# A change to a kernel

A Trainium2 kernel in raw Bass for eight cores. Each change is traced through the code before it is run; then its result is given, and at the end why.

## The inputs

From the reference program:

~~~python
D_MODEL = 1024
BATCH = 2
SEQ = 8192
DEPTH = 1
MLA_HEADS = 8
MLA_Q_LORA = 256
MLA_KV_LORA = 128
MLA_NOPE_DIM = 64
MLA_ROPE_DIM = 32
MLA_V_DIM = 64
FOX_HEADS = 8
FOX_HEAD_DIM = 64
D_FF = 4 * D_MODEL
Q_BLOCK = 128
ROPE_THETA = 10000.0
NORM_EPS = 1e-6
MAX_POS_OFFSET = 1024
FORGET_BIAS_LO = 1.0
FORGET_BIAS_HI = 6.0
IN_SPLITS = (MLA_Q_LORA, MLA_KV_LORA, MLA_ROPE_DIM,
             FOX_HEADS * FOX_HEAD_DIM, FOX_HEADS * FOX_HEAD_DIM, FOX_HEADS * FOX_HEAD_DIM,
             FOX_HEADS, D_MODEL, D_MODEL)
D_IN = sum(IN_SPLITS)
FORGET_COL_START = sum(IN_SPLITS[:6])
kernel_name = "hybrid_mla_fox_gated_block"
def setup_inputs(seed: int = 0) -> dict:
    key = jax.random.key(seed)
    ks = jax.random.split(key, 20)
    L = DEPTH
    def w(k, shape, fan_in):
        return jax.random.normal(k, shape, jnp.float32) * fan_in ** -0.5
    def gain(k, shape):
        return 1.0 + 0.05 * jax.random.normal(k, shape, jnp.float32)
    x = jax.random.normal(ks[0], (BATCH, SEQ, D_MODEL), jnp.float32)
    offset = jax.random.randint(ks[1], (BATCH, 1), 0, MAX_POS_OFFSET, dtype=jnp.int32)
    positions = (offset + jnp.arange(SEQ, dtype=jnp.int32)[None, :]).astype(jnp.int32)
    b_in = 0.02 * jax.random.normal(ks[2], (L, D_IN), jnp.float32)
    forget_bias = jnp.linspace(FORGET_BIAS_LO, FORGET_BIAS_HI, FOX_HEADS, dtype=jnp.float32)
    b_in = b_in.at[:, FORGET_COL_START:FORGET_COL_START + FOX_HEADS].add(forget_bias)
    return {
        "x": x,
        "positions": positions,
        "ln_pre_mix": gain(ks[3], (L, D_MODEL)),
        "ln_post_mix": gain(ks[4], (L, D_MODEL)),
        "ln_pre_mlp": gain(ks[5], (L, D_MODEL)),
        "ln_post_mlp": gain(ks[6], (L, D_MODEL)),
        "w_in": w(ks[7], (L, D_MODEL, D_IN), D_MODEL),
        "b_in": b_in,
        "q_a_norm": gain(ks[8], (L, MLA_Q_LORA)),
        "w_uq": w(ks[9], (L, MLA_Q_LORA, MLA_HEADS * (MLA_NOPE_DIM + MLA_ROPE_DIM)), MLA_Q_LORA),
        "kv_a_norm": gain(ks[10], (L, MLA_KV_LORA)),
        "w_uk": w(ks[11], (L, MLA_KV_LORA, MLA_HEADS * MLA_NOPE_DIM), MLA_KV_LORA),
        "w_uv": w(ks[12], (L, MLA_KV_LORA, MLA_HEADS * MLA_V_DIM), MLA_KV_LORA),
        "w_o_mla": w(ks[13], (L, MLA_HEADS * MLA_V_DIM, D_MODEL), MLA_HEADS * MLA_V_DIM),
        "w_o_fox": w(ks[14], (L, FOX_HEADS * FOX_HEAD_DIM, D_MODEL), FOX_HEADS * FOX_HEAD_DIM),
        "w_out": w(ks[15], (L, D_MODEL, D_MODEL), D_MODEL),
        "w_ff1": w(ks[16], (L, D_MODEL, D_FF), D_MODEL),
        "w_ff2": w(ks[17], (L, D_FF, D_MODEL), D_FF),
    }
~~~

## The kernel

This version passes the check below. Parts that the changes do not touch are left out, as marked.

~~~python
# ... lines 1 to 3 stand in the diff
import ml_dtypes
import concourse.bass as bass
import concourse.mybir as mybir
from concourse.bass_utils import run_bass_kernel_spmd
F32 = mybir.dt.float32
BF16 = mybir.dt.bfloat16
I32 = mybir.dt.int32
AF = mybir.ActivationFunctionType
ALU = mybir.AluOpType
S = 8192
# ... lines 14 to 21 left out
ENGINES = ("pe", "act", "dve", "pool", "sp")
NKV, NVV, NQ, NPT, LAG = 3, 2, 3, 4, 2
STEPS = {"identf": 2, "vones": 2, "consts": 5, "norm_st": 3, "ck_rs": 2, "flog_a": 2, "flog_act": 2, "flog_b": 6,
         "fcum_ev": 4, "ropek": 2, "cq_st": 3, "qrope": 2, "W_st": 3, "h2_st": 3, "y_st": 2, "rope0": 6, "ropetab": 6,
         "gate_act": lambda k, h: 1 if k in (0, 3) else 3, "y_add": lambda j, t: 2 if (j, t) == (3, 3) else 1}
RING = {
# ... lines 28 to 36 left out
TRANSFERS = {"rowt_ld": 5, "pos_ld": 3, "bckr_ld": 2, "o_st": 2, "ot_ld": 3, "ones_st": 8, "gbcB_ld": 2, "kt_ld": 2, "wukv_ld": 2,
             "q_ld": lambda u: 1 if u // 2 % 8 < 4 else 2, "out_st": lambda j, t: 2 if (j, t) == (3, 3) else 1}
SHARED = {
    "setup_pool": ("identf", "onesm", "vones", "ones_rows", "ropetab"), "setup_dve": ("consts", "posf", "rope0", "colb_ev"), "sines": ("sin0", "sin_tab"),
    "emptied": ("tr_ev", "kproj_ev", "krotT_ev", "ukproj_ev", "uvproj_ev", "qfox_ev", "qfull_ev", "qT_ev", "h2T_ev"),
    "log_forget": ("flog_a", "flog_b"), "latents": ("ckn", "cqn"), "forget_split": ("fcum_ev", "fT_ev"), "forget_mm": ("fcum", "fT"),
    "x1_h2": ("W_mul", "h2_mul"), "latentsT": ("cknT", "cqT"), "latentsT_ev": ("cknT_ev", "cqT_ev"), "latent_rstd": ("ck_rs", "cq_st"),
# ... lines 44 to 60 stand in the diff
    if q < j:
        banks = [[(b, 0, 512, False)] for b in range(16 * q, 16 * q + 16)]
    else:
# ... lines 64 to 70 left out
GROUPS = []
for n_, (j_, pr_, q_, a_) in enumerate(PIECES):
    gs_ = piece_groups(j_, q_)
    for i_, b_ in enumerate(gs_):
# ... lines 75 to 81 left out
PIECES_TO = [sum(PIECES_OF[:j]) for j in range(5)]
def make_plan():
    P = Plan()
# ... lines 85 to 100 stand in the diff
    P.on("sp", 0, "gbcA_ld")
    for n in range(1, 4):
        P.on("sp", 0, "x_ld", n)
    P.on("sp", 0, "mask_ld")
    P.on("pool", 1, "wC_ld")
    for task in ("pos_ld", "rowt_ld", "bckr_ld", "tri_ld"):
# ... lines 107 to 109 left out
    for task in ("wfv_ld", "wukv_ld"):
# ... lines 111 to 174 left out
    def own(p, t):
# ... lines 176 to 204 left out
        for hf in range(2):
# ... lines 206 to 230 left out
    def pool_now(*task):
        return lambda: P.on("pool", 0, *task)
    def ones_rows():
# ... lines 234 to 239 left out
        for _ in range(n):
# ... lines 241 to 276 left out
    yl, marks = [], []
    qst = [q_steps(k) for k in range(4)]
    for p in range(16):
        mine = [(0.0, lambda t=t, p=p: own(p, t)) for t in range(4)]
# ... lines 281 to 284 left out
        end = qs[-1]
# ... lines 286 to 299 left out
    def load_piece(n):
        j, pr, q, a = PIECES[n]
        lag = max(0.0, earliest[0] - P.now)
# ... lines 303 to 307 left out
    def loads_upto(n, lim):
        while loaded[0] <= n and loaded[0] < lim:
            load_piece(loaded[0])
            loaded[0] += 1
    flying = []
# ... lines 313 to 319 stand in the diff
            P.on("dve", 250, "o_ev", u)
            P.on("sp", 1200, "o_st", u)
# ... lines 322 to 328 stand in the diff
            pv()
    def x_steps(j):
        return [(2 * sum(b[2] for bank in G[4] for b in bank) / 2.4, lambda g=g: x_step(g)) for g, G in enumerate(GROUPS) if G[0] == j]
    def merge(xs, ys, end=0.97, after_y=None):
        tx, ty = sum(c for c, _ in xs), sum(c for c, _ in ys)
        i = k = 0
        dx, dy = 0.0, 0.0
        while i < len(xs) or k < len(ys):
            if k == len(ys) and after_y is not None:
                after_y()
                after_y = None
            fx = 2.0 if i >= len(xs) else dx / (end * tx)
            fy = 3.0 if k >= len(ys) else dy / ty
            if fy <= fx:
                dy += ys[k][0]
                ys[k][1]()
                k += 1
            else:
                dx += xs[i][0]
                xs[i][1]()
                i += 1
    for _, step in yl[:marks[0]]:
        step()
    banks["list"] = [0, 1]
    early[0] = False
# ... lines 354 to 364 left out
    def load_ot(j, i):
        lag = 1500 if (j, i) == (3, 7) else 0
# ... lines 367 to 382 left out
        for hf in range(2):
# ... lines 384 to 396 left out
    def ot_steps(j):
        return [(0.4, lambda i=i: load_ot(j, i)) for i in range(8)]
    def post_steps(j):
        out = [(0.0, lambda: load_sg(j, 0)), (0.0, lambda: load_sg(j, 1))]
        out += [(1.9, lambda oc=oc: Yp(j, oc)) for oc in range(8)]
        for t in range(4):
# ... lines 403 to 425 stand in the diff
    xs3 = x_steps(3)
    n_p = len(xs3) // 8
    merge(xs3[:n_p * 7], ps, end=0.97)
    for k, (_, step) in enumerate(xs3[n_p * 7:]):
        step()
        if k % 3 == 2 and k >= 6 and len(ot3) > 1:
            ot3.pop(0)[1]()
    while flying:
        pv()
    for g in (len(GROUPS) - 2, len(GROUPS) - 1):
# ... lines 436 to 442 stand in the diff
        banks["list"], banks["i"] = lst, cnt[0]
# ... lines 444 to 450 stand in the diff
    P.on("sp", 0, "gbcC_ld")
    for kc in range(32):
        P.on("sp", 0, "w2_ld", kc)
    for j in range(4):
        if j:
            for oc in range(32):
                FF1(j, oc, "pool" if oc % 2 else "dve")
        if j + 1 < 4:
            P.on("sp", 0, "h2_ld", j + 1)
        P.on("sp", 0, "x1_ld", j, 0)
        for t in range(4):
# ... lines 462 to 468 stand in the diff
            for hf in range(2):
                P.on("dve", 1800, "FF2_ev", j, t, hf)
            P.on("dve" if (j, t) == (3, 3) else "pool", 3500, "y_add", j, t)
            P.on("sp", 6000, "out_st", j, t)
    return P, ybank, first_users
class Marks:
    def __init__(self, orders):
        count, self.of, homes = {}, {}, {}
        for eng, order in orders.items():
            for task in order:
                homes.setdefault(SEM_OF.get(task[0], task[0]), set()).add(eng)
        for eng, order in orders.items():
            for task in order:
                name, ix = task[0], task[1:]
                sem, by = SEM_OF.get(name, name), STEPS.get(name, 1)
                if callable(by):
                    by = by(*ix)
                if is_dma(name):
                    sem = f"{name}{RING[name](*ix)}" if name in RING else name
                    by = TRANSFERS.get(name, 1)
                    by = 16 * (by(*ix) if callable(by) else by)
                elif len(homes[sem]) > 1:
                    sem = f"{sem}_{eng}"
                count[sem] = count.get(sem, 0) + by
                self.of[task] = (sem, count[sem])
        self.final = count
class Engine:
# ... lines 496 to 510 stand in the diff
        return nc.dram_tensor(name, list(shape), dt, kind="Internal")
    xb_h = din("xb", [S, D])
    xo_h = din("xo", [NOWN, D])
# ... lines 514 to 558 left out
    xb, xo, outp = xb_h.ap(), xo_h.ap(), out_h.ap()
    def bcast_rows(h, off, n):
        return bass.AP(h, off, [[0, 128], [1, n]])
    es0, esX, esY, esM, esP, esR, esT = [contextlib.ExitStack() for _ in range(7)]
# ... lines 563 to 577 stand in the diff
        SP = [es0.enter_context(nc.psum_tensor(f"sp{k}", [128, 1024], F32)) for k in range(2)]
        OA = [es0.enter_context(nc.psum_tensor(f"oa{k}", [128, 512], F32)) for k in range(2)]
        YB = [es0.enter_context(nc.psum_tensor(f"yb{k}", [128, 512], F32)) for k in range(2)]
# ... lines 581 to 589 left out
        identf = sb(es0, "identf", [128, 128], F32)
# ... lines 591 to 621 left out
        posf = sb(esY, "posf", [128, 80], F32)
        rc = sb(esY, "rc", [128, 64], F32)
        triU = sb(esY, "triU", [128, 128], F32)
        onesm = sb(esY, "onesm", [128, 128], F32)
# ... lines 626 to 629 left out
        vst = sb(esY, "vst", [128, 4, 520], BF16)
        vmst = sb(esY, "vmst", [128, 4, 520], BF16)
        ckr = sb(esY, "ckr", [128, 4, 168], F32)
        ckn = sb(esY, "ckn", [128, 4, 128], BF16)
# ... lines 634 to 647 left out
        cqn = sb(esY, "cqn", [128, 4, 256], BF16)
# ... lines 649 to 658 left out
        Y_TASKS = ("norm_st", "norm_mul", "tr", "tr_ev", "ckr", "ckr_ev", "ck_sq", "ck_rs", "ckn", "flog_a", "flog_act", "flog_b", "ropek",
# ... lines 660 to 667 left out
        otm = sb(esP, "otm", [128, 2, 4, 512], BF16)
# ... lines 669 to 674 left out
        xo_t = sb(esP, "xo_t", [128, D], F32)
# ... lines 676 to 712 left out
        def st_y(t):
            return stat[:, 48 + 4 * (t % 2):52 + 4 * (t % 2)]
        GATE_ORDER = [(k, h) for k in (1, 2, 3, 0) for h in range(8)]
# ... lines 716 to 723 stand in the diff
            def mm8(out, lhsT, rhs, task):
                for fc in range(8):
# ... lines 726 to 731 stand in the diff
                if name == "colb":
                    pe.wait_ge(*done("rowt_ld"))
                    pe.wait_ge(*done("identf"))
                    e.matmul(yf(*task)[:, 0:NROW], lhsT=bass.AP(qtmp, 0, [[512, NROW], [1, 128]]), rhs=identf[0:NROW, 0:NROW], start=True, stop=True).then_inc(*signal(*task))
                elif name == "tr":
                    n, = ix
                    pe.wait_ge(*done("norm_mul", n))
                    pe.wait_ge(*done("consts"))
# ... lines 740 to 742 left out
                elif name == "ckr":
                    p, t = ix
                    pe.wait_ge(*done("tr_ev", 4 * p + t))
                    pe.wait_ge(*done("wC_ld"))
                    mm8(yf(*task)[:, 0:168], lambda fc: hT[:, p % 2, fc, t * 128:(t + 1) * 128], lambda fc: wC[:, fc, :], task)
                elif name == "kproj":
                    p, m = ix
                    for t in range(4):
                        pe.wait_ge(*done("tr_ev", 4 * p + t))
                    pe.wait_ge(*done("wfk_ld", m))
                    mm8(yf(*task), lambda fc: wfk[:, m, fc, :], lambda fc: hT[:, p % 2, fc, :], task)
                elif name == "vproj":
                    p, t = ix
                    pe.wait_ge(*done("tr_ev", 4 * p + t))
# ... lines 757 to 812 left out
                elif name == "qfull":
                    k, t, hf = ix
# ... lines 815 to 835 left out
                elif name == "qk":
                    g, = ix
                    j, pr, q, a, grp, first, last, n = GROUPS[g]
# ... lines 839 to 861 left out
                elif name == "pv":
                    g, = ix
                    j, pr, q, a, grp, first, last, n = GROUPS[g]
# ... lines 865 to 884 left out
                elif name == "W":
                    j, t, hf = ix
# ... lines 887 to 900 left out
                elif name == "FF2":
                    j, t, hf = ix
# ... lines 903 to 909 left out
        def evacuate(eng, e, task):
# ... lines 911 to 952 left out
            elif name == "qfull_ev":
                k, t, hf = ix
                if 4 * k + t:
                    eng.wait_ge(*done("qrope", *prev4(k, t, 1)))
                    eng.wait_ge(*done("qb_cp", *prev4(k, t, 1)))
                if t == 0 and k >= 2:
                    eng.wait_ge(*done("gate_act", k - 1, 7))
                dst, src = qf[:, hf * 384:(hf + 1) * 384], yf(*mm)[:, 0:384]
            elif name == "qT_ev":
                k, t = ix
                if 4 * k + t:
                    eng.wait_ge(*done("qm_st", *prev4(k, t, 1)))
                dst, src = qmst[:], yh(*mm)[0:96, :].rearrange("p (h t) -> p h t", h=8)
            elif name == "h2T_ev":
                j, t = ix
                if j:
                    eng.wait_ge(*done("H2_st", j - 1))
# ... lines 970 to 972 left out
            elif e is nc.scalar:
                i = e.activation(out=dst, in_=src, func=AF.Copy)
            elif bias is not None:
                i = e.tensor_scalar(out=dst, in0=src, scalar1=bias, scalar2=None, op0=ALU.add)
# ... lines 977 to 984 stand in the diff
                e.activation(out=st[:, 3:4], in_=st[:, 0:1], func=AF.Ln, scale=1.0 / n_feat, bias=cst[:, 0:1]).then_inc(*signal(*task))
# ... lines 986 to 991 stand in the diff
                    e.dma_start(out=posi[:, 64:80], in_=poso_h.ap()).then_inc(*signal(*task))
                    e.dma_start(out=rc[:], in_=ropec_h.ap()).then_inc(*signal(*task))
                elif name == "rowt_ld":
                    for r0, C_, h_, off in colv.values():
# ... lines 996 to 1001 left out
                elif name == "bfv_ld":
                    act.wait_ge(*done("x_ld", 3))
# ... lines 1004 to 1006 left out
                elif name == "sin0":
                    act.wait_ge(*done("rope0"))
                    e.activation(out=csb[:, 0], in_=csb[:, 0], func=AF.Sin).then_inc(*signal(*task))
                elif name == "sin_tab":
                    act.wait_ge(*done("ropetab", 3))
                    e.activation(out=tabs, in_=tabs, func=AF.Sin).then_inc(*signal(*task))
                elif name == "norm_st":
                    n, = ix
                    act.wait_ge(*done("x_ld", n))
# ... lines 1016 to 1066 left out
                elif name == "exp":
                    g, = ix
                    grp, pr = GROUPS[g][4], GROUPS[g][1]
# ... lines 1070 to 1083 left out
                elif name == "h2_st":
                    j, t = ix
                    act.wait_ge(*done("W_add", j, t))
# ... lines 1087 to 1091 left out
                elif name == "FF1_ev":
                    j, oc = ix
                    act.wait_ge(*done("FF1", j, oc))
                    if 32 * j + oc >= 2:
                        act.wait_ge(*done("sq", *divmod(32 * j + oc - 2, 32)))
                    e.activation(out=rl[:, oc % 2, :], in_=yf("FF1", j, oc), func=AF.Relu).then_inc(*signal(*task))
                elif name == "y_sq":
                    j, t, hf = ix
                    act.wait_ge(*done("FF2", j, t, hf))
                    if hf == 0 and 4 * j + t >= 2:
                        act.wait_ge(*done("FF2_ev", *prev4(j, t, 2), 1))
                    e.activation(out=junk2[:, hf * 512:(hf + 1) * 512], in_=yf("FF2", j, t, hf), func=AF.Square,
                                 accum_out=st_y(t)[:, hf:hf + 1]).then_inc(*signal(*task))
                elif name == "y_st":
                    j, t = ix
                    act.wait_ge(*done("y_sum", j, t))
# ... lines 1108 to 1116 stand in the diff
                    e.memset(cst[:, 0:1], EPS)
                    e.memset(cst[:, 1:2], 1.0).then_inc(*signal(*task))
                    e.tensor_copy(out=ident[:], in_=identf[:]).then_inc(*signal(*task))
                    e.tensor_copy(out=IE[:, 0:128], in_=identf[:]).then_inc(*signal(*task))
                    e.tensor_scalar(out=IE[:, 128:160], in0=identf[:, 0:32], scalar1=-1.0, scalar2=None, op0=ALU.mult).then_inc(*signal(*task))
                    e.memset(Rt[:], 0.0).then_inc(*signal(*task))
                elif name == "posf":
                    dve.wait_ge(*done("pos_ld"))
                    e.tensor_copy(out=posf[:], in_=posi[:]).then_inc(*signal(*task))
# ... lines 1126 to 1128 left out
                elif name == "rope0":
                    dve.wait_ge(*done("posf"))
                    rope_angles(e, dve, csb[:, 0].rearrange("p n f -> p (n f)"), big[:, 4096:5120].bitcast(F32), 0, task)
                elif name == "norm_mul":
                    n, = ix
                    dve.wait_ge(*done("norm_st", n))
                    dve.wait_ge(*done("gbcA_ld"))
# ... lines 1136 to 1260 left out
                elif name == "gate_ev":
                    k, gi = ix
                    hf = gi % 2
# ... lines 1264 to 1285 left out
                elif name == "rden":
                    j, i_ = ix
                    dve.wait_ge(*done("den_ld", j, i_))
                    e.reciprocal(out=den[:, i_, :], in_=den[:, i_, :]).then_inc(*signal(*task))
                elif name == "otm":
                    j, i_ = ix
# ... lines 1292 to 1302 left out
                elif name == "W_ev":
                    j, t, hf = ix
# ... lines 1305 to 1327 left out
                elif name == "FF2_ev":
                    j, t, hf = ix
# ... lines 1330 to 1333 left out
                    e.scalar_tensor_tensor(out=yo[:, t % 2, hf * 512:(hf + 1) * 512], in0=yf("FF2", j, t, hf), scalar=st_y(t)[:, 2:3],
                                           in1=gbcC[:, hf * 512:(hf + 1) * 512], op0=ALU.mult, op1=ALU.mult).then_inc(*signal(*task))
# ... lines 1336 to 1344 left out
        def rope_angles(e, eng, dst, kq, n0, task):
# ... lines 1346 to 1348 left out
            eng.wait_ge(*done(*task, left=5))
            e.tensor_tensor(out=a3, in0=a3, in1=bass.AP(rc, 32, [[64, 128], [0, 16], [1, 32]]), op=ALU.add).then_inc(*signal(*task))
            eng.wait_ge(*done(*task, left=4))
            e.tensor_scalar(out=kq, in0=dst, scalar1=float(1.0 / (2 * PI)), scalar2=MAGIC, op0=ALU.mult, op1=ALU.add).then_inc(*signal(*task))
            eng.wait_ge(*done(*task, left=3))
            e.tensor_scalar(out=kq, in0=kq, scalar1=-MAGIC, scalar2=float(-2 * PI), op0=ALU.add, op1=ALU.mult).then_inc(*signal(*task))
            eng.wait_ge(*done(*task, left=2))
            e.tensor_tensor(out=dst, in0=dst, in1=kq, op=ALU.add).then_inc(*signal(*task))
            eng.wait_ge(*done(*task, left=1))
            e.tensor_scalar(out=dst, in0=dst, scalar1=-PI, scalar2=PI, op0=ALU.max, op1=ALU.min).then_inc(*signal(*task))
        def square(e, eng, task):
            j, oc = task[1:]
            eng.wait_ge(*done("FF1_ev", j, oc))
            if j:
                eng.wait_ge(*done("FF2", j - 1, 3, 1))
            else:
# ... lines 1365 to 1373 stand in the diff
                    pool.wait_ge(*done(*task, left=1))
                    e.affine_select(out=identf[:], in_=identf[:], pattern=[[-1, 128]], compare_op=ALU.not_equal, fill=1.0, base=0,
                                    channel_multiplier=1).then_inc(*signal(*task))
                elif name == "onesm":
                    e.memset(onesm[:], 1.0).then_inc(*signal(*task))
# ... lines 1379 to 1385 left out
                elif name == "wfk_ld":
                    m, = ix
                    if m:
                        pool.wait_ge(*done("x_ld", m))
# ... lines 1390 to 1407 left out
                elif name == "wo_ld":
                    i_, = ix
# ... lines 1410 to 1413 left out
                elif name == "wout_ld":
                    kc, = ix
# ... lines 1416 to 1418 left out
                elif name == "ff1_ld":
                    kc, = ix
# ... lines 1421 to 1423 left out
                elif name == "ff2_cast":
                    i_, = ix
# ... lines 1426 to 1465 left out
                elif name == "qb_cp":
                    k, t = ix
                    pool.wait_ge(*done("qfull_ev", k, t, 0))
                    pool.wait_ge(*done("qfull_ev", k, t, 1))
# ... lines 1470 to 1473 left out
                elif name == "mg":
                    j, oc = ix
                    pool.wait_ge(*done("Y_ev", j, oc, 1))
# ... lines 1477 to 1479 left out
                elif name == "W_add":
                    j, t = ix
                    pool.wait_ge(*done("W_mul", j, t))
                    pool.wait_ge(*done("xo_ld", j, t))
# ... lines 1484 to 1486 left out
                elif name == "y_add":
                    j, t = ix
                    pool.wait_ge(*done("FF2_ev", j, t, 1))
                    pool.wait_ge(*done("x1_ld", j, t))
# ... lines 1491 to 1499 stand in the diff
                    if n >= 4:
                        sp.wait_ge(*done("norm_mul", n - 4))
                    e.dma_start(out=xt[:, n % 4, :], in_=xb[n * 128:(n + 1) * 128, :]).then_inc(*signal(*task))
                elif name == "gbcA_ld":
# ... lines 1504 to 1506 left out
                elif name == "tab_st":
                    k, = ix
                    sp.wait_ge(*done("sin_tab"))
                    e.dma_start(out=TAB[k], in_=tabs[:, k * 512:(k + 1) * 512]).then_inc(*signal(*task))
                elif name == "rope_ld":
                    k, = ix
                    sp.wait_ge(*done("tab_st", 3))
                    if k >= 2:
                        sp.wait_ge(*done("ropek", 4 * k - 5))
                    e.dma_start(out=csb[:, k % 2].rearrange("p n f -> p (n f)"), in_=TAB[k - 1]).then_inc(*signal(*task))
                elif name == "ropeo_ld":
                    sp.wait_ge(*done("tab_st", 3))
                    e.dma_start(out=cso[:].rearrange("p n f -> p (n f)"), in_=TAB[3]).then_inc(*signal(*task))
                elif name == "ones_st":
                    sp.wait_ge(*done("ones_rows"))
# ... lines 1522 to 1593 left out
                elif name == "kt_ld":
                    n, = ix
                    j, pr, q, a = PIECES[n]
                    h, s, cols = 2 * (pr % 4) + a, n % NKV, slice(q * 2048, (q + 1) * 2048)
# ... lines 1598 to 1606 left out
                    else:
# ... lines 1608 to 1611 left out
                        e.dma_start(out=KT[0:64, s, :], in_=KTf[h * 64:(h + 1) * 64, cols]).then_inc(*signal(*task))
                        e.dma_start(out=KT[64:70, s, :], in_=bass.AP(KFX, h * S + q * 2048, [[8 * S, 6], [1, 2048]])).then_inc(*signal(*task))
                elif name == "vv_ld":
                    i_, = ix
                    j, pr, q, a = PIECES[2 * i_]
                    if i_ >= NVV:
                        sp.wait_ge(*done("pv", GROUP_END[2 * (i_ - NVV) + 1]))
                    sp.wait_ge(*done("vm_st" if pr < 4 else "vf_st", 4 * q + 3))
                    e.dma_start(out=VV[:, i_ % NVV, :], in_=(Vm if pr < 4 else Vf)[pr % 4, :, q * 2080:(q + 1) * 2080]).then_inc(*signal(*task))
                elif name == "o_st":
                    u, = ix
                    j, mixer, h = u // 16, u // 8 % 2, u % 8
                    sp.wait_ge(*done("o_ev", u))
                    e.dma_start(out=OT[mixer, h * 64:(h + 1) * 64, j * 512:(j + 1) * 512], in_=osb[0:64, u % 2, :]).then_inc(*signal(*task))
                    e.dma_start(out=DEN.ap()[j, u % 16:u % 16 + 1, :], in_=osb[64:65, u % 2, :]).then_inc(*signal(*task))
                elif name == "gbcB_ld":
                    for sem, value in final(*Y_TASKS):
                        sp.wait_ge(sem, value)
                    e.dma_start(out=gbcB[:, 0, :], in_=bcast_rows(g_post_mix_h, 0, D)).then_inc(*signal(*task))
                    e.dma_start(out=gbcB[:, 1, :], in_=bcast_rows(g_pre_mlp_h, 0, D)).then_inc(*signal(*task))
                elif name == "den_ld":
                    j, i_ = ix
                    for sem, value in final(*Y_TASKS):
                        sp.wait_ge(sem, value)
# ... lines 1636 to 1647 stand in the diff
                    n = 8 * j + i_
                    if n >= 2:
                        sp.wait_ge(*done("otm", *divmod(n - 2, 8)))
                    sp.wait_ge(*done("rdn_st", j, i_))
                    e.dma_start(out=otu[:, i_ % 2, :], in_=OT[i_ // 4, i_ % 4 * 128:(i_ % 4 + 1) * 128, j * 512:(j + 1) * 512]).then_inc(*signal(*task))
                    for hh in range(2):
                        e.dma_start(out=rbc[64 * hh:64 * hh + 64, i_ % 2, :], in_=bass.AP(RDN, (2 * n + hh) * 512, [[0, 64], [1, 512]])).then_inc(*signal(*task))
                elif name == "sg_ld":
                    j, oc = ix
                    for sem, value in final(*Y_TASKS):
                        sp.wait_ge(sem, value)
                    if 8 * j + oc >= 2:
                        sp.wait_ge(*done("Y_ev", *divmod(8 * j + oc - 2, 8), 1))
                    e.dma_start(out=sgt[:, oc % 2], in_=SG[:, oc, :, j * 512:(j + 1) * 512].rearrange("m p x -> p m x")).then_inc(*signal(*task))
                elif name == "xo_ld":
                    j, t = ix
                    if 4 * j + t:
                        sp.wait_ge(*done("W_add", *prev4(j, t, 1)))
                    r0 = j * 512 + t * 128
                    e.dma_start(out=xo_t[:], in_=xo[r0:r0 + 128, :]).then_inc(*signal(*task))
                elif name == "x1_st":
                    j, t = ix
                    r0 = j * 512 + t * 128
                    sp.wait_ge(*done("W_add", j, t))
                    e.dma_start(out=X1[r0:r0 + 128, :], in_=x1t[:, t % 2, :]).then_inc(*signal(*task))
                elif name == "H2_st":
                    j, = ix
                    for t in range(4):
                        sp.wait_ge(*done("h2T_ev", j, t))
                    e.dma_start(out=H2T[j].rearrange("p (c t) -> p c t", c=8), in_=h2st[:]).then_inc(*signal(*task))
                elif name == "h2_ld":
                    j, = ix
                    sp.wait_ge(*done("H2_st", j))
                    if j:
                        sp.wait_ge(*done("FF1", j - 1, 31))
                    e.dma_start(out=h2T[:], in_=H2T[j].rearrange("p (c t) -> p c t", c=8)).then_inc(*signal(*task))
                elif name == "gbcC_ld":
                    for sem, value in final(*P_TASKS):
                        sp.wait_ge(sem, value)
                    e.dma_start(out=gbcC[:], in_=bcast_rows(g_post_mlp_h, 0, D)).then_inc(*signal(*task))
                elif name == "w2_ld":
                    kc, = ix
                    sp.wait_ge(*done("ff2_cast", 31))
# ... lines 1691 to 1694 left out
                    else:
                        for sem, value in final(*P_TASKS):
                            sp.wait_ge(sem, value)
                    e.dma_start(out=w2(kc), in_=FF2b[:, kc * D:(kc + 1) * D]).then_inc(*signal(*task))
                elif name == "x1_ld":
                    j, t = ix
                    for sem, value in final(*P_TASKS):
                        sp.wait_ge(sem, value)
                    r0 = j * 512 + t * 128
                    sp.wait_ge(*done("x1_st", j, t))
                    if 4 * j + t >= 2:
                        sp.wait_ge(*done("y_add", *prev4(j, t, 2)))
                    e.dma_start(out=x1l[:, t % 2, :], in_=X1[r0:r0 + 128, :]).then_inc(*signal(*task))
                elif name == "out_st":
                    j, t = ix
                    r0 = j * 512 + t * 128
                    if (j, t) == (3, 3):
                        for hf in range(2):
                            hs = slice(hf * 512, (hf + 1) * 512)
                            sp.wait_ge(*done("y_add", j, t, left=1 - hf))
                            e.dma_start(out=outp[r0:r0 + 128, hs], in_=yo[:, t % 2, hs]).then_inc(*signal(*task))
                    else:
                        sp.wait_ge(*done("y_add", j, t))
# ... lines 1718 to 1742 stand in the diff
    return np.concatenate([own, np.setdiff1d(np.arange(128), own)])
def _host_consts(g):
    q = 32 * g + np.arange(32)
# ... lines 1746 to 1805 left out
~~~

## The check

Each version is built for the chip and then run in the instruction-level simulator with its race detector on. The run must end, and the outputs must be finite and agree with the reference within bounds. A version can fail by a data race, a semaphore race, a deadlock, NaN or inf, wrong values, a read of memory that it has not written, or a refusal by the build. The simulator fills memory that was never written with NaN and refuses most reads of bytes that still belong to an earlier tile. The race detector takes semaphore waits and drains, with what follows from them, as order. Queue order serves between TensorE's matmuls and transposes, except in the row-tile case below; on another engine it does not order a compute instruction's write after an earlier compute instruction's read, whatever the distance. It also counts as data races, when nothing orders them, two engines on one PSUM bank and 32-partition quadrant, reads included; two matmuls from different row tiles of one tiling mode into one bank and quadrant; and two Pool instructions in which different Q7 cores both read or both write the same 16 partitions, the cores being counted from each operand's start partition. A wait on an engine's compute instruction covers its earlier compute instructions. Most reads of SBUF or PSUM bytes last written under another tensor's name are refused, padding included.

## Change 1, to the kernel above

~~~diff
--- before.py
+++ after.py
@@ -1,3 +1,4 @@
+import collections
 import contextlib
 import itertools
 import numpy as np
@@ -44,17 +45,104 @@
     "rstd": ("W_st", "h2_st", "y_st"), "up_mm": ("ukproj", "uvproj"),
 }
 SEM_OF = {name: sem for sem, names in SHARED.items() for name in names}
+NS = {"identf": 500, "consts": 1500, "onesm": 250, "vones": 3800, "ones_rows": 1800, "posf": 300, "rope0": 5000, "ropetab": 8000, "sin0": 2000, "sin_tab": 3300,
+      "colb_ev": 300, "norm_st": 1750, "norm_mul": 1280, "ckr_ev": 330, "ck_sq": 500, "ck_rs": 650, "ckn": 1400, "flog_a": 550, "flog_act": 700,
+      "flog_b": 1900, "ropek": 2500, "vproj_ev": 693, "cknT_ev": 480, "fcum_ev": 1000, "fT_ev": 610, "own": 411, "cq_ev": 420, "cq_st": 1250, "cqn": 351,
+      "cqT_ev": 690, "qrope": 2200, "qb_cp": 710, "gate_ev": 751, "gate_fin": 694, "o_ev": 683, "rden": 203, "otm": 745, "Y_ev": 690, "mg": 1264,
+      "W_ev": 690, "W_st": 1800, "W_mul": 1283, "W_add": 2408, "h2_st": 1800, "h2_mul": 1283, "FF1_ev": 597, "y_sq": 790, "y_sum": 160, "y_st": 650,
+      "FF2_ev": 746, "tr_ev": 690, "kproj_ev": 750, "krotT_ev": 412, "ukproj_ev": 686, "uvproj_ev": 687, "qfox_ev": 750, "qfull_ev": 552, "qT_ev": 690,
+      "h2T_ev": 690, "gate_act": lambda k, h: 1050 if k in (0, 3) else 3500, "exp": lambda g: 130 + 0.87 * sum(b[2] for bank in GROUPS[g][4] for b in bank)}
+NS_ACT = {"tr_ev": 1020, "kproj_ev": 690, "krotT_ev": 590, "ukproj_ev": 600, "uvproj_ev": 600, "qfox_ev": 680, "qfull_ev": 492, "qT_ev": 1020, "h2T_ev": 1020}
+KB = {"x_ld": 512, "gbcA_ld": 512, "mask_ld": 16, "pos_ld": 80, "rowt_ld": 16, "bckr_ld": 80, "tri_ld": 64, "wC_ld": 672, "wfk_ld": 512, "wfv_ld": 2048, "wukv_ld": 512,
+      "bfv_ld": 256, "bcq_ld": 128, "wcq_ld": 1024, "wfq_ld": 512, "wuq_ld": 768, "wg_ld": 512, "wo_ld": 512, "wout_ld": 512, "ff1_ld": 2048, "ff2_cast": 768,
+      "kf_st": 128, "ku_st": 128, "vf_st": 520, "vm_st": 520, "kr_st": 32, "kfx_st": 24, "qfx_st": 24, "qf_st": 128, "qm_st": 192, "sg_st": 256, "ho_st": 1024,
+      "ho_ld": 1024, "tab_st": 256, "rope_ld": 256, "ropeo_ld": 256, "ones_st": 200, "kt_ld": 384, "vv_ld": 520, "q_ld": 96, "o_st": 130, "den_ld": 4, "rdn_st": 4,
+      "ot_ld": 512, "sg_ld": 256, "gbcB_ld": 1024, "xo_ld": 512, "x1_st": 512, "H2_st": 1024, "h2_ld": 1024, "gbcC_ld": 512, "w2_ld": 256, "x1_ld": 512, "out_st": 512}
 class Plan:
     def __init__(self):
         self.now = 0.0
-        self.tasks = {e: [] for e in ENGINES}
-    def pe(self, cost, *task):
-        self.tasks["pe"].append((self.now, len(self.tasks["pe"]), task))
+        self.tasks = []
+    def pe(self, cost, *task, stream="y"):
+        self.tasks.append((self.now, "pe " + stream, task, cost))
         self.now += cost
     def on(self, eng, lag, *task):
-        self.tasks[eng].append((self.now + lag, len(self.tasks[eng]), task))
-    def order(self, eng):
-        return [task for _, _, task in sorted(self.tasks[eng])]
+        name, ix = task[0], task[1:]
+        cost = NS.get(name, 0)
+        if name == "sq":
+            cost = 513 if eng == "dve" else 1060
+        elif name == "y_add":
+            cost = 1400 if eng == "dve" else 2350
+        self.tasks.append((self.now + lag, eng, task, cost(*ix) if callable(cost) else cost))
+    def walk(self, eng):
+        mine = {"pe": ("pe x", "pe y"), "dve": ("dve", "any")}.get(eng, (eng,))
+        return [task for _, e, task, _ in self.tasks if e in mine]
+    def orders(self, needs):
+        by_name, left, waiting = {}, {}, {}
+        for _, _, task, _ in self.tasks:
+            by_name.setdefault(task[0], []).append(task)
+            left[task] = 0
+        groups = {n for ns in needs.values() for n in ns if n[0] == "all"}
+        for gr in groups:
+            left[gr] = 0
+            for name in gr[1:]:
+                for task in by_name[name]:
+                    waiting.setdefault(task, []).append(gr)
+                    left[gr] += 1
+        for task, ns in needs.items():
+            for n in set(ns):
+                if n != task:
+                    waiting.setdefault(n, []).append(task)
+                    left[task] += 1
+        line, heads = {}, {}
+        for k, (t, e, task, cost) in enumerate(self.tasks):
+            line.setdefault((e, "" if e[:2] == "pe" else task[0]), collections.deque()).append((t, k, task, cost))
+        users = {"pe": ("pe x", "pe y"), "act": ("act", "any"), "dve": ("dve", "any"), "pool": ("pool",), "sp": ("sp",)}
+        lines = {e: [line[x] for x in line if x[0] in u] for e, u in users.items()}
+        kind = {id(line[x]): x[0] for x in line}
+        order, free, wire = {e: [] for e in ENGINES}, {e: 0.0 for e in ENGINES}, {e: 0.0 for e in ENGINES}
+        now, events, count, seq = 0.0, [], 0, 0
+        self.begun, self.ended = {}, {}
+        while count < len(self.tasks):
+            for e in ENGINES:
+                if free[e] > now:
+                    continue
+                best = None
+                for q in lines[e]:
+                    if q and left[q[0][2]] == 0 and (best is None or q[0] < best[0]):
+                        best = q
+                if best is None:
+                    continue
+                t, k, task, cost = best.popleft()
+                order[e].append(task)
+                self.begun[task] = now
+                if e == "act" and kind[id(best)] == "any":
+                    cost = NS_ACT[task[0]]
+                seq += 1
+                if is_dma(task[0]):
+                    free[e] = now + (550 if e == "pool" else 60)
+                    wire[e] = max(wire[e], now) + KB[task[0]] * (8.0 if e == "pool" else 4.0)
+                    end = wire[e] + 1800
+                else:
+                    free[e] = now + cost
+                    end = free[e] + 80
+                events += [(free[e], seq, None), (end, seq, task)]
+            assert events, [q[0][2] for e in lines for q in lines[e] if q]
+            now = min(x[0] for x in events)
+            past = sorted((x for x in events if x[0] <= now), key=lambda x: x[:2])
+            events = [x for x in events if x[0] > now]
+            for t, _, task in past:
+                if task is None:
+                    continue
+                self.ended[task] = t
+                count += 1
+                ended = [task]
+                while ended:
+                    for n in waiting.get(ended.pop(), ()):
+                        left[n] -= 1
+                        if left[n] == 0 and n[0] == "all":
+                            ended.append(n)
+        self.length = now
+        return order
 def is_dma(name):
     return name.endswith(("_ld", "_st", "_cast")) and name not in ("norm_st", "cq_st", "W_st", "h2_st", "y_st")
 def piece_groups(j, q):
@@ -85,16 +173,14 @@
     ybank, last_user = {}, {}
     banks = {"list": list(range(8)), "i": -1}
     early = [True]
-    n_ev = [0]
-    def y(cost, *task):
+    def y(cost, *task, stream="y"):
         banks["i"] += 1
         b = banks["list"][banks["i"] % len(banks["list"])]
         ybank[task] = (b, last_user.get(b))
         last_user[b] = task
-        P.pe(cost, *task)
+        P.pe(cost, *task, stream=stream)
     def ev(*task):
-        n_ev[0] += 1
-        P.on("act" if early[0] and n_ev[0] % 3 == 0 else "dve", 250, *task)
+        P.on("any" if early[0] else "dve", 250, *task)
     P.on("pool", 0, "identf")
     P.on("dve", 0, "consts")
     P.on("sp", 0, "x_ld", 0)
@@ -313,7 +399,7 @@
     def pv():
         g = flying.pop(0)
         j, pr, q, a, grp, first, last, n = GROUPS[g]
-        P.pe(sum(b[2] for bank in grp for b in bank) / 2.4, "pv", g)
+        P.pe(sum(b[2] for bank in grp for b in bank) / 2.4, "pv", g, stream="x")
         loads_upto(n + NKV - 1, limit[0])
         if last:
             u = (j * 8 + pr) * 2 + a
@@ -322,7 +408,7 @@
     def x_step(g):
         cols = sum(b[2] for bank in GROUPS[g][4] for b in bank)
         loads_upto(GROUPS[g][7], len(PIECES))
-        P.pe(cols / 2.4, "qk", g)
+        P.pe(cols / 2.4, "qk", g, stream="x")
         P.on("act", 200, "exp", g)
         flying.append(g)
         if len(flying) > LAG:
@@ -403,23 +489,19 @@
             out.append((3.7, lambda t=t: W(j, t)))
             if t:
                 out.append((0.6, lambda t=t: WB(j, t - 1)))
-        if j == 3:
-            out.append((14.0, pause))
         out.append((0.6, lambda: WB(j, 3)))
         return out
     def post_ahead(j):
         a = post_steps(j)
         return a[:10] + (ot_steps(j + 1) if j < 2 else []) + a[10:]
-    def pause():
-        pass
     ps = []
     for j in range(3):
-        ps_j = ([(2.5, pause)] + ot_steps(0) + [(2.5, pause)] if j == 0 else []) + post_ahead(j)
+        ps_j = (ot_steps(0) if j == 0 else []) + post_ahead(j)
         if j == 0:
             for kc in range(8):
-                ps_j.insert(13 + 2 * kc, (1.0, pool_now("wout_ld", kc)))
+                ps_j.insert(11 + 2 * kc, (1.0, pool_now("wout_ld", kc)))
         for kc in range((1, 3, 4)[j]):
-            ps_j.insert((38 if j == 0 else 5) + 3 * kc, (0.0, pool_now("ff1_ld", (0, 1, 4)[j] + kc)))
+            ps_j.insert((36 if j == 0 else 5) + 3 * kc, (0.0, pool_now("ff1_ld", (0, 1, 4)[j] + kc)))
         ps += ps_j
     ps.append((0.0, lambda: P.on("sp", 0, "h2_ld", 0)))
     ot3 = ot_steps(3)
@@ -436,7 +518,7 @@
         last_user[2 + 2 * (g % 2)] = last_user[3 + 2 * (g % 2)] = ("qk", g)
     last_user[6], last_user[7] = ("unit", 62), ("unit", 63)
     def FF1(j, oc, sq):
-        y(1750, "FF1", j, oc)
+        y(1750, "FF1", j, oc, stream="x")
         P.on("act", 250, "FF1_ev", j, oc)
         P.on(sq, 1000, "sq", j, oc)
     def with_banks(lst, cnt, step):
@@ -444,7 +526,7 @@
         step()
         cnt[0] = banks["i"]
     cnt_p, cnt_f = [-1], [-1]
-    sp_ = [(c, lambda f=f: with_banks([0, 1, 6, 7], cnt_p, f)) for c, f in ot3 + [(14.0, pause)] + post_steps(3)]
+    sp_ = [(c, lambda f=f: with_banks([0, 1, 6, 7], cnt_p, f)) for c, f in ot3 + post_steps(3)]
     sf_ = [(1.75, lambda oc=oc: with_banks([2, 3, 4, 5], cnt_f, lambda: FF1(0, oc, "pool" if oc % 4 == 3 else "dve"))) for oc in range(32)]
     merge(sf_, sp_, end=0.7)
     banks["list"] = list(range(8))
@@ -462,7 +544,7 @@
             if t + 1 < 4:
                 P.on("sp", 0, "x1_ld", j, t + 1)
             for hf in range(2):
-                y(6950, "FF2", j, t, hf)
+                y(6950, "FF2", j, t, hf, stream="x")
                 P.on("act", 250, "y_sq", j, t, hf)
             P.on("dve", 1100, "y_sum", j, t)
             P.on("act", 1200, "y_st", j, t)
@@ -496,15 +578,30 @@
     def __init__(self, e):
         self.e = e
         self.seen = {}
+    def begin(self, task):
+        pass
     def wait_ge(self, sem, value):
         if self.seen.get(sem.name, 0) < value:
             self.e.wait_ge(sem, value)
             self.seen[sem.name] = value
+class Rehearsal(Engine):
+    def __init__(self, needs):
+        self.needs, self.task = needs, None
+    def begin(self, task):
+        self.task = task
+        if task is not None:
+            self.needs.setdefault(task, [])
+    def wait_ge(self, sem, value):
+        if self.task is not None:
+            self.needs[self.task].append(sem)
+    def nothing(self, *args, **kwargs):
+        return self
+    matmul = transpose = activation = tensor_copy = tensor_tensor = tensor_scalar = scalar_tensor_tensor = nothing
+    reciprocal = memset = affine_select = dma_start = then_inc = nothing
 def build_program(dbg=False):
     nc = bass.Bass("TRN2", target_bir_lowering=False)
     plan, ybank, first_users = make_plan()
-    order = {e: plan.order(e) for e in ENGINES}
-    marks = Marks(order)
+    order = {e: plan.walk(e) for e in ENGINES}
     def din(name, shape, dt=F32):
         return nc.dram_tensor(name, list(shape), dt, kind="ExternalInput")
     def dscr(name, shape, dt):
@@ -563,15 +660,21 @@
     def sb(es, name, shape, dt, side="left"):
         return es.enter_context(nc.sbuf_tensor(name, list(shape), dt, side=side))
     with es0:
-        S_ = {name: es0.enter_context(nc.semaphore(name)) for name in sorted(marks.final)}
+        S_, marks_of = {}, {}
         def done(*task, left=0):
-            sem, value = marks.of[task]
+            if not marks_of:
+                return task, 0
+            sem, value = marks_of[task]
             return S_[sem], value - left
         def signal(*task):
-            return S_[marks.of[task][0]], 16 if is_dma(task[0]) else 1
+            if not marks_of:
+                return task, 0
+            return S_[marks_of[task][0]], 16 if is_dma(task[0]) else 1
         def final(*names):
+            if not marks_of:
+                return [(("all",) + names, 0)]
             ends = {}
-            for task, (sem, value) in marks.of.items():
+            for task, (sem, value) in marks_of.items():
                 if task[0] in names:
                     ends[sem] = max(ends.get(sem, 0), value)
             return [(S_[sem], value) for sem, value in ends.items()]
@@ -716,8 +819,7 @@
         GATE_NO = {kh: i for i, kh in enumerate(GATE_ORDER)}
         def prev4(a, b, back):
             return divmod(4 * a + b - back, 4)
-        def tensor(e):
-            pe = Engine(e)
+        def tensor(e, pe):
             def bank(*task):
                 if ybank[task][1] is not None:
                     pe.wait_ge(*freed(ybank[task][1]))
@@ -726,6 +828,7 @@
                     i = e.matmul(out, lhsT=lhsT(fc), rhs=rhs(fc), start=(fc == 0), stop=(fc == 7))
                 i.then_inc(*signal(*task))
             for task in order["pe"]:
+                pe.begin(task)
                 name, ix = task[0], task[1:]
                 if name in ybank_names:
                     bank(*task)
@@ -977,8 +1080,7 @@
             else:
                 i = e.tensor_copy(out=dst, in_=src)
             i.then_inc(*signal(*task))
-        def scalar(e):
-            act = Engine(e)
+        def scalar(e, act):
             def rstd(st, n_feat, task):
                 act.wait_ge(*done(*task, left=2))
                 act.wait_ge(*done("consts"))
@@ -986,6 +1088,7 @@
                 act.wait_ge(*done(*task, left=1))
                 e.activation(out=st[:, 2:3], in_=st[:, 3:4], func=AF.Exp, scale=-0.5).then_inc(*signal(*task))
             for task in order["act"]:
+                act.begin(task)
                 name, ix = task[0], task[1:]
                 if name == "pos_ld":
                     e.dma_start(out=posi[:, 0:64], in_=posb_h.ap()).then_inc(*signal(*task))
@@ -1108,9 +1211,9 @@
                     rstd(st_y(t), D, task)
                 else:
                     evacuate(act, e, task)
-        def vector(e):
-            dve = Engine(e)
+        def vector(e, dve):
             for task in order["dve"]:
+                dve.begin(task)
                 name, ix = task[0], task[1:]
                 if name == "consts":
                     dve.wait_ge(*done("identf"))
@@ -1365,9 +1468,9 @@
                 for sem, value in final(*X_TASKS):
                     eng.wait_ge(sem, value)
             e.tensor_tensor(out=aT[:, oc, :], in0=rl[:, oc % 2, :], in1=rl[:, oc % 2, :], op=ALU.mult).then_inc(*signal(*task))
-        def gpsimd(e):
-            pool = Engine(e)
+        def gpsimd(e, pool):
             for task in order["pool"]:
+                pool.begin(task)
                 name, ix = task[0], task[1:]
                 if name == "identf":
                     e.memset(identf[:], 0.0).then_inc(*signal(*task))
@@ -1491,9 +1594,9 @@
                     e.tensor_tensor(out=yo[:, t % 2, :], in0=yo[:, t % 2, :], in1=x1l[:, t % 2, :], op=ALU.add).then_inc(*signal(*task))
                 else:
                     raise ValueError(task)
-        def sync(e):
-            sp = Engine(e)
+        def sync(e, sp):
             for task in order["sp"]:
+                sp.begin(task)
                 name, ix = task[0], task[1:]
                 if name == "x_ld":
                     n, = ix
@@ -1636,12 +1739,16 @@
                     n = 8 * j + i_
                     if j:
                         sp.wait_ge(*done("rdn_st", j - 1, i_))
+                    if n >= 4:
+                        sp.wait_ge(*done("rden", *divmod(n - 4, 8)))
                     sp.wait_ge(*done("o_st", 2 * n))
                     sp.wait_ge(*done("o_st", 2 * n + 1))
                     e.dma_start(out=den[:, i_, :], in_=bass.AP(DEN, n * 1024, [[8, 128], [1, 8]])).then_inc(*signal(*task))
                 elif name == "rdn_st":
                     j, i_ = ix
                     sp.wait_ge(*done("rden", j, i_))
+                    if 8 * j + i_ >= 4:
+                        sp.wait_ge(*done("otm", *divmod(8 * j + i_ - 4, 8)))
                     e.dma_start(out=bass.AP(RDN, (8 * j + i_) * 1024, [[8, 128], [1, 8]]), in_=den[:, i_, :]).then_inc(*signal(*task))
                 elif name == "ot_ld":
                     j, i_ = ix
@@ -1718,25 +1825,34 @@
                         e.dma_start(out=outp[r0:r0 + 128, :], in_=yo[:, t % 2, :]).then_inc(*signal(*task))
                 else:
                     raise ValueError(task)
+            sp.begin(None)
             for sem, value in final("out_st"):
                 sp.wait_ge(sem, value)
         ybank_names = {task[0] for task in ybank}
+        needs = {}
+        for program in (tensor, scalar, vector, gpsimd, sync):
+            silent = Rehearsal(needs)
+            program(silent, silent)
+        order.update(plan.orders(needs))
+        marks = Marks(order)
+        S_.update((name, es0.enter_context(nc.semaphore(name))) for name in sorted(marks.final))
+        marks_of.update(marks.of)
         with nc.Block() as block:
             @block.sync
             def _(e):
-                sync(e)
+                sync(e, Engine(e))
             @block.tensor
             def _(e):
-                tensor(e)
+                tensor(e, Engine(e))
             @block.scalar
             def _(e):
-                scalar(e)
+                scalar(e, Engine(e))
             @block.vector
             def _(e):
-                vector(e)
+                vector(e, Engine(e))
             @block.gpsimd
             def _(e):
-                gpsimd(e)
+                gpsimd(e, Engine(e))
     return nc
 def _perm(g):
     own = 32 * g + np.arange(32)
~~~

### Trace

1. Hunks in order.
 - Imports: `collections`.
 - Cost tables `NS`, `NS_ACT`, `KB`; `Plan` keeps one task list; `orders(needs)` is a list scheduler; `walk` gives creation order.
 - `make_plan`: `y`/`pv`/`x_step`/`FF1`/`FF2` name a PE stream; `ev` issues on "any" (ACT or DVE) early, else DVE.
 - `pause` entries dropped; insertion offsets 13→11 and 38→36.
 - `Engine.begin` and `Rehearsal` added.
 - `done`, `signal`, `final` return task names until `marks_of` is filled; semaphores are created later.
 - The five engine functions take a second argument and call `begin`.
 - `den_ld` gains a wait on `rden` n-4; `rdn_st` gains a wait on `otm` n-4.
 - A rehearsal runs, then `plan.orders`, `Marks`, and the real emission.

2. How is the new order decided? `line.setdefault((e, "" if e[:2] == "pe" else task[0]), ...)` makes one FIFO per engine and task name; PE gets two, x and y. For a free engine the loop takes the smallest `(t, k)` among heads satisfying `left[q[0][2]] == 0`. A head that is not ready is skipped and a later one of another name goes instead. So every task is held back only by its own printed waits and by older tasks of its own name. Queue position behind a task of another name no longer protects anything. In the former version `sorted(self.tasks[eng])` fixed that position.

3. Can the order deadlock? `needs` comes from the waits in the rehearsal; a task is placed only after its `waiting` predecessors have ended in the model. Each per-engine order is therefore a subsequence of one topological order. Self waits such as `done(*task, left=1)` are skipped by `if n != task`; on the engine they wait for the task's own earlier increments. `final(*names)` gives a group `("all",...)` counted over `by_name`. For an unprinted name the lookup cannot be checked, but the former `final` used the same lists. No cycle arises from the printed lines.

4. Are semaphore values right after reordering? `Marks(order)` runs on the new orders and counts along each engine. For "emptied", tasks now lie on ACT or DVE as the scheduler chose; `len(homes[sem]) > 1` appends the engine name, so no semaphore gets compute increments from two engines. Steps of a task are emitted together, so `left` still names its own increments. `Engine.seen` is keyed by `sem.name` on the real semaphore and rehearsals use another class, so nothing stale is carried over. Closed.

5. Do the rehearsal stubs cover the calls? Printed calls are `matmul`, `activation`, `tensor_copy`, `tensor_tensor`, `tensor_scalar`, `scalar_tensor_tensor`, `reciprocal`, `memset`, `affine_select`, `dma_start`, `then_inc`; all are in `nothing`, with `transpose`. `e is nc.scalar` is false in rehearsal, so "any" tasks run the DVE branch there; waits are recorded the same in the printed part. Left-out lines cannot be checked.

6. `den_ld` and `rdn_st` additions: at n = 4, (0,4) waits for `rden`(0,0); `divmod(n - 4, 8)` gives (0,0). At n = 31 it gives (3,3). `rden`(0,0) needs `den_ld`(0,0), which is older in its own FIFO. `rdn_st`(0,4) waits for `otm`(0,0), which needs loads of piece 0 only as far as `ot_ld` shows: `rdn_st`(0,0). No cycle. These waits supply order that queue position once gave, which raises the question of other tasks that leaned on position.

7. Go through SP tasks touching the tensors of the later phase `esP`. `gbcB_ld`, `den_ld` and `sg_ld` each loop over `final(*Y_TASKS)`, so their tiles take over bytes from the Y phase. `ot_ld` waits for `rdn_st`, then `rden`, then `den_ld`: covered. `x1_st` waits for `W_add`, downstream of that. `h2_ld` waits for `H2_st`.

8. `xo_ld`: the branch is printed whole. Its only wait is `if 4 * j + t: sp.wait_ge(*done("W_add", *prev4(j, t, 1)))`. For (0,0) the condition is 0, so there is no wait. It writes `xo_t`, declared `xo_t = sb(esP, "xo_t", [128, D], F32)`, 4096 bytes per partition, from the input `xo`. Formerly it stood in the sorted SP queue beside the post-mix tasks, behind `den_ld` and `sg_ld` of group 0 whose Y waits the queue had already passed.

9. When does it go now? Rehearsal gives `needs[("xo_ld",0,0)] = []`, so `left` is 0 at time 0 and it heads its own line. SP issues `x_ld` 0..3, `gbcA_ld`, `mask_ld` and whatever else is ready, at 60 ns each. `x_ld` 4 needs `norm_mul` 0: load 0 ends at 512·4+1800 = 3848 ns, then `norm_st` 1750 and `norm_mul` 1280. Well before that SP is free with no older ready head, and takes `xo_ld`(0,0). Its large `t` only ranks it last among ready heads; it does not delay it. So the DMA is issued in the first microseconds of the kernel.

10. Does `xo_t` share bytes with Y tensors? `esP` tiles are allocated on the default left side after the `Y_TASKS` tuple, and the loads into `den`, `gbcB` and `sgt` wait for all Y tasks for that reason. Among the first `esP` tiles, `otm` takes 8 KiB, followed by a few left-out lines and `xo_t`. `esY` holds `vst` and `vmst` at 4160 bytes each, `ckr` 2688, `posf`, `rc`, `cqn`, and more. The exact addresses stand in left-out lines, so the overlap is inferred, strongly, rather than summed.

11. With overlap, the early DMA write meets writes and reads by Y tasks on other engines, and no semaphore orders them: `W_add` waits for `xo_ld`, but no Y task does. The Y task has no wait on `xo_ld` and `xo_ld` has none on it. This is an unordered access pair. Later `W_add` would also read bytes last written under another name.

12. Are other tasks exposed? `FF1_ev` follows `FF1`, `W_mul` follows `W_st`; `x1_ld`, `gbcC_ld` and `w2_ld` carry their own `final(*P_TASKS)`. `rope_ld` 1 has `tab_st` 3; `rope_ld` 2 has `ropek` 3. The pool loads `wo_ld` and `wout_ld` have left-out waits.

13. Weighing: construction of the schedule is sound and deadlock-free, but it needs every task to carry its own waits, and `xo_ld`(0,0) carries none. The race detector would report it during the Y phase, before `W_add` can read stale names. The forecast is a data race; the remaining doubt is the unprinted address of `xo_t`.

Verdict before the run: it fails with a data race (chance of passing: 23 in 100).

### Result

The version failed with a data race.

~~~text
RaceCondition: Single-core race (core 0)
WRITE(xo_t) without proper synchronization with prior op WRITE(vst) which is Pool instruction #13, but this WRITE is only synchronized with Pool instructions through #4. The current op is SDMA packets on HWDGE queue of SP (qSPDynamicHW) engines 0,1,2,3,4,5,6,7,8,9,10,11,12,13,14,15 (#6 on engine 0).
Prior Instruction I-25319 :  PL Memset out=[dt.bfloat16@vst_set:[[2080, 128], [1, 2080]]] mode=Const constant=16256  update:S[setup_pool]++1
Current Instruction I-52 :  SP DMACopy out=[dt.float32@xo_t_set:[[1024, 128], [1, 1024]]] in=[dt.float32@xo_set:[[1024, 128], [1, 1024]]] queue=qSPDynamicHW mode=Copy oob_is_err=True cce_op=AluOpType.bypass single_packet=False ant_dge_precooked=True  update:S[xo_ld0]+=16
~~~

## Trying a fix

Steps 8 to 11 found this fault: Pool #13 is the memset of `vst`, I-52 is `xo_ld`(0,0) into `xo_t`, ordered only behind Pool #4. The load needs the `final(*Y_TASKS)` waits of its neighbours `sg_ld` and `den_ld`. No other printed late-phase load lacks them.

~~~diff
--- before.py
+++ after.py
@@ -1769,4 +1769,6 @@
                 elif name == "xo_ld":
                     j, t = ix
+                    for sem, value in final(*Y_TASKS):
+                        sp.wait_ge(sem, value)
                     if 4 * j + t:
                         sp.wait_ge(*done("W_add", *prev4(j, t, 1)))
~~~

The rehearsal now records the Y group as a need of every `xo_ld`, so the scheduler places the load after the Y phase and the emitted waits order it behind the users of `vst`. No Y task depends on `xo_ld`, so no cycle arises. The memset is likely covered through `Y_TASKS` and its stores. The main risk is a second task, in left-out lines, that also leaned on queue position and was hidden by this early stop. Chance of passing: 66 in 100.

The patched version passed the check.

The pass confirms that the added waits close the race; the patched version was not run on a chip. It cures the fault and gives up only the early first load of `xo_t`. That "No other printed late-phase load lacks them" is false as worded: `ot_ld` and `h2_ld` print no `final(*Y_TASKS)` and get that order through `rdn_st` and `H2_st`. The forecast's coverage of the memset was a guess at left-out lines.

## Why change 1 failed

The deciding rule comes from the check: a write into bytes that another engine wrote earlier needs semaphore order, and a place in a queue gives it only through waits that the queue has already passed. Before the change the sorted SP order likely put this load behind such waits; the line placing it is not printed. The hazard is not the simulator's alone: the page "Trainium Architecture — The Big Picture" of the Trainium skill says unsynced concurrent access to one memory is a real hazard.

The trace in hindsight. Step 8, with step 9, decided it. Step 2 overstates its rule: on the PE the two lines are by stream, so a task there is also held behind every older task of its stream, x or y, whatever its name, and that position still orders it. Step 12 overstates `w2_ld`: its `final(*P_TASKS)` stands only under the printed `else:`, and the other branches are left out. Neither touches the verdict.

Step 10 inferred the overlap from unprinted addresses; the message settles it. The former place of `xo_ld` in step 8 and "`W_mul` follows `W_st`" in step 12 rest on left-out lines. The second fault of step 11, `W_add` reading bytes under another name, was never reached in the failing run, and the patched version passed without it.

To carry over. When a fixed queue order is replaced by a scheduler that sees only each task's own waits, check that every task carries the waits it once got from its place, above all the first trip of every load into reused SBUF: where the only wait stands under a condition such as `if 4 * j + t:`, that trip has no order behind the bytes' former users.
